# A change to a kernel

A Trainium2 kernel in raw Bass. Each change is traced through the code before it is run; then its result is given, and at the end why.

## The inputs

From the reference program:

~~~python
D_MODEL = 1024
BATCH = 1
SEQ = 256
DEPTH = 2
GRID_W = 64
CTX_LEN = 256
D_FF = 2816
CONV_WIDTH = 31
CONV_PAD = (CONV_WIDTH - 1) // 2
N_Q_HEADS = 16
N_KV_HEADS = 4
HEAD_DIM = 64
WINDOW = 128
BLOCK = 128
ROPE_BASE = 10000.0
NORM_EPS = 1e-6
N_MOD = 9
N_CONV_LAYERS = (DEPTH + 1) // 2
N_ATTN_LAYERS = DEPTH // 2
Q_DIM = N_Q_HEADS * HEAD_DIM
KV_DIM = N_KV_HEADS * HEAD_DIM
N_HEADS = D_MODEL // HEAD_DIM
MOBA_HEADS = N_HEADS // 2
DIL_HEADS = N_HEADS - MOBA_HEADS
MOBA_BLOCK = 256
MOBA_TOPK = 3
MOBA_QCHUNK = 16
DIL_PAIRS = ((128, 1), (512, 4), (2048, 16))
DIL_BLOCK = 128
NSA_HEADS = N_HEADS
NSA_GROUPS = 4
NSA_HPG = NSA_HEADS // NSA_GROUPS
NSA_CMP_LEN = 32
NSA_CMP_STRIDE = 16
NSA_CMP_HIDDEN = 2 * HEAD_DIM
NSA_SEL_BLOCK = 64
NSA_SEL_TOPN = 16
NSA_WINDOW = 512
NSA_WIN_BLOCK = 128
NSA_QCHUNK = 32
NSA_FORCE = 1.0e6
REL_BUCKETS = 32
REL_MAX_DIST = 2048
FFN_HIDDEN = -((-8 * D_MODEL) // (3 * 256)) * 256
PLE_DIM = 256
N_EVEN = (DEPTH + 1) // 2
def setup_inputs(seed=0):
    out = dict(first_inputs(seed))
    for name, value in second_inputs(seed + 1).items():
        if name != "x":
            out[name + "_2"] = value
    return out
def setup_inputs(seed=0):
    import zlib
    import numpy as np
    out = dict(_drawn_inputs(seed))
    spreads = {}
    factors = {'conv_pw1_b': 8.0,
     'conv_dw_b': 5.316,
     'conv_ln_b': 7.179,
     'conv_pw2_b': 4.038,
     'attn_sink': 8.0,
     'norm_mix_2': 8.0,
     'norm_ffn_2': 5.176,
     'norm_ple_2': 200.0,
     'qn_moba_2': 8.0,
     'kn_moba_2': 8.0,
     'qn_dil_2': 8.0,
     'kn_dil_2': 8.0,
     'qn_nsa_2': 8.0,
     'kn_cmp_2': 100.314,
     'kn_slc_2': 8.0,
     'kn_win_2': 8.0,
     'cmp_k_pos_2': 8.0,
     'cmp_k_b1_2': 64.0,
     'cmp_k_b2_2': 187.564,
     'cmp_v_pos_2': 24.371,
     'cmp_v_b1_2': 200.0,
     'cmp_v_b2_2': 64.0}
    for name, (base, spread) in spreads.items():
        noise = np.random.default_rng([zlib.crc32(name.encode()), seed]).standard_normal(out[name].shape)
        drawn = base * np.exp(spread * noise) if base else spread * noise
        out[name] = jnp.asarray(drawn.astype(out[name].dtype))
    for name, factor in factors.items():
        out[name] = (out[name] * factor).astype(out[name].dtype)
    return out
~~~

## The kernel

This version passes the check below. Parts that the changes do not touch are left out, as marked.

~~~python
from contextlib import ExitStack
import numpy as np
import concourse.bass as bass
from concourse import mybir
F32 = mybir.dt.float32
F32R = mybir.dt.float32r
ALU = mybir.AluOpType
ACT = mybir.ActivationFunctionType
AX = mybir.AxisListType
P = 128
D = 1024
DT = D // P
S = 256
# ... lines 14 to 41 left out
def line_tables():
# ... lines 43 to 45 left out
    count = np.zeros(384)
    for window, dil in ((128, 1), (512, 4), (2048, 16)):
        count += (d >= 0) & (d % dil == 0) & (d // dil <= window // dil)
    causal = np.where(d >= 0, 0.0, MASKED)
    dilated = np.where(count > 0, np.log(np.maximum(count, 1)), MASKED)
# ... lines 51 to 63 left out
def small_constants():
    i = np.arange(P)
    ident = np.eye(P)
# ... lines 67 to 76 left out
    return np.concatenate([ident, blocks, np.ones((P, P)), rot, valid.reshape(P, -1), pick], 1).astype(np.float32)
# ... lines 78 to 87 left out
VCOL = {}
# ... lines 89 to 91 left out
    _at += _n
NVEC = _at
NCONST = 4 * P + 2 * NCMP + 4
class Stage:
    def __init__(self, kind, slabs=0, T=S, mod=None, layer=0, ada=0, gate=None, how=None, gain=None, what=None):
        self.kind, self.slabs, self.T, self.mod, self.layer = kind, slabs, T, mod, layer
        self.ada, self.gate, self.how, self.gain, self.what = ada, gate, how, gain, what
        self.late, self.feeds, self.norm, self.both, self.direct = False, None, None, False, False
        self.next_norm, self.carried = None, False
# ... lines 101 to 106 stand in the diff
    home = 0
    for st in plan:
        if st.kind == "norm":
            home = 0 if st.T == 2 * S and plan[plan.index(st) + 1].kind != "qkv" else 48
        st.home = home
        st.g_home = 80 if st.T == 2 * S else 0
def make_plan():
    st = [Stage("start"), Stage("ada", ada=10)]
    both = 2 * S
    for layer in range(2):
        st += [Stage("mods", mod=0, layer=layer, gate=None if layer else False),
               Stage("norm", T=both, how="mod", mod=0)]
        st += ffn_stages(layer, both, ada=18 if layer else 22, mod=0)
# ... lines 120 to 125 left out
        if layer == 0:
            st += [Stage("pw1", 8, T=both), Stage("conv"), Stage("pw2", 4, T=both, mod=1),
                   Stage("mods", mod=2, layer=0, gate=False),
                   Stage("norm", T=both, how="mod", mod=2),
                   Stage("up", 22, T=both, ada=22), Stage("mods", mod=2, layer=0, gate=True),
# ... lines 131 to 150 left out
    for i, norm in enumerate(st):
        if norm.kind == "norm" and norm.how == "gain" and st[i + 1].kind in ("up", "plegate"):
# ... lines 153 to 155 left out
    for i, norm in enumerate(st):
        if norm.kind == "norm" and st[i - 1].kind == "plegate":
            st[i - 1].next_norm, norm.carried = norm, True
# ... lines 159 to 167 left out
def plan_with_counts():
    at = dict(up=0, rs=0, inv=0, direct=0, add=0, n=0, m=0, u=0, h=0, sq=0, sum=0, std=0, g=0, q=0, att=0, qk=0, gp=0, ple=0)
    plan = make_plan()
    made, before = 0, None
    for st in plan:
        st.made = made
        st.add0, st.up0, st.rs0 = at["add"], at["up"], at["rs"]
        st.n0, st.m0, st.g0, st.q0, st.qk0, st.att0 = at["n"], at["m"], at["g"], at["q"], at["qk"], at["att"]
        st.gp0, st.ple0, st.inv0, st.direct0 = at["gp"], at["ple"], at["inv"], at["direct"]
        st.u0, st.h0, st.sq0, st.sum0, st.std0 = at["u"], at["h"], at["sq"], at["sum"], at["std"]
        at["n"] += st.slabs
        groups = dict(up=22, pw1=8, down=4, pw2=4, wo=4, plegate=4, pleproj=2, conv=2)
        at["m"] += st.slabs if st.kind in ("qkv", "qknorm", "nsa", "att") else groups.get(st.kind, 0)
        if st.kind == "up":
            at["g"] += 11
            at["gp"] += 11 if st.late else 0
            at["q"] += st.ada
        elif st.kind == "ada":
            at["q"] += st.ada
        elif st.kind == "norm":
# ... lines 188 to 191 left out
            at["up"] += st.items // 2 if st.shared else 0
# ... lines 193 to 205 left out
        elif st.kind in ("qknorm", "nsa"):
# ... lines 207 to 210 left out
        if st.kind in ("down", "pw2", "wo", "ada"):
# ... lines 212 to 214 left out
        if st.kind in ("norm", "conv"):
            st.summed = st.kind == "norm" and before in ("down", "pw2", "wo", "ada")
            st.summed |= st.carried
# ... lines 218 to 220 left out
        if st.kind not in ("mods", "pleload", "pleproj"):
            before = st.kind
    return plan, at["n"]
# ... lines 224 to 252 left out
def build(nc, slabs_d, x_d, vec_d, const_d, w2_d, tab_d, hot_d, rope_d, mask_d, p_d, out_d, stop_after=None):
    plan, NS = plan_with_counts()
    if stop_after is not None:
        end = plan[stop_after]
        end.kind = "end"
        plan = plan[:stop_after] + [end]
        NS = plan[-2].n0 + plan[-2].slabs + 2
    opening = plan[3]
    lines_d = nc.dram_tensor("lines_dram", (NH, 768), F32, kind="Internal").ap()
    skew_d = nc.dram_tensor("skew_dram", (P, 2 * NH * 384), F32, kind="Internal").ap()
    with ExitStack() as ctx:
        def sb(name, shape, dt=F32, where=ctx):
            return where.enter_context(nc.sbuf_tensor(name, shape, dt))
        def sem(name):
            return ctx.enter_context(nc.semaphore(name))
# ... lines 268 to 282 left out
        eps = sb("eps", [P, 1])
# ... lines 284 to 290 left out
        rs_tok = sb("rs_tok", [P, 4])
# ... lines 292 to 340 left out
        ident = const[:, 0:P]
        headones = const[:, P:2 * P]
        ones = const[:, 2 * P:3 * P]
        rot = const[:, 3 * P:4 * P]
        pick = const[:, NCONST - 4:NCONST]
        valid = const[:, 4 * P:NCONST - 4].rearrange("p (q c) -> p q c", q=2)
        sq = gate_sb
        ub2 = ubuf[:, :, :, :].rearrange("p a s t -> p (a s) t")
        ub = prod[:, :, :].rearrange("p a (b c) -> p (a b) c", c=S)
        acc = ctx.enter_context(nc.psum_tensor("acc", [P, 2, 2, 512], F32))
# ... lines 351 to 356 stand in the diff
        ada_used = sem("ada_used")
        hi_half = sem("hi_half")
        hi_ready = sem("hi_ready")
        lo_half = sem("lo_half")
        lo_ready = sem("lo_ready")
        half_used = sem("half_used")
        slab_used = sem("slab_used")
        acc_free = [sem("acc_free0"), sem("acc_free1")]
        loaded = sem("loaded")
# ... lines 366 to 394 left out
        dve_step = sem("dve_step")
        act_step = sem("act_step")
        lines_ready = sem("lines_ready")
# ... lines 398 to 465 left out
        def conv_out(j):
            e = j - PE_TILES[0]
            return acc[:, e // 2, e % 2, :]
        v_bank = acc[:, 0, 1, :]
        def turn_bank(st, u):
            if st.what == "ab":
                return acc[:, 0, 1, :] if u > 24 and u % 2 else acc[:, 1, 1, :]
            return acc[:, u % 2, 1, :]
        def out_bank(st, pair):
            return acc[:, (pair + st.m0) % 2, 0, :]
        def ada_bank(st, p):
            return B[2 + p % 2] if st.kind == "ada" else B[2]
# ... lines 478 to 487 left out
        def scaled_row(engine, st, k):
# ... lines 489 to 495 left out
            r = sums if st.how == "mod" else rs
            return engine.scalar_tensor_tensor(dst, x[:, c, cols], g, r[:, cols], ALU.mult, ALU.mult)
        @block.sync
        def _(sp):
# ... lines 500 to 524 left out
            for st in plan:
                if st.kind != "up" or not st.ada:
                    continue
                n, a, turns = st.n0, st.q0, st.ada // 2
# ... lines 529 to 553 left out
            nsa = [st for st in plan if st.kind == "nsa"][0]
# ... lines 555 to 558 left out
            x_final(sp, plan[-1])
# ... lines 560 to 562 left out
        def _(pool):
            nc.gpsimd.memset(eps[:, :], EPS).then_inc(eps_ready, 1)
# ... lines 565 to 595 left out
            for st in plan:
# ... lines 597 to 633 left out
        def _(act):
# ... lines 635 to 648 left out
            def preload(func):
                at = next(spares)
                nc.scalar.activation(spare[:, at:at + 1], eps[:, :], func)
# ... lines 652 to 657 left out
            def ada_rows(st, p, i=0):
                swap = st.kind == "ada"
# ... lines 660 to 664 left out
            def squares(st, first, last):
                for c in range(first, last):
                    if c >= 2:
                        act.wait_ge(sum_done, st.sum0 + c - 1)
                    nc.scalar.activation(sq[:, c % 2, 0:st.T], x[:, c, 0:st.T], ACT.Square).then_inc(sq_ready, 1)
            def root(st):
                act.wait_ge(sum_done, st.sum0 + (1 if st.summed else DT))
                if st.late:
                    nc.scalar.activation(rs[:, 0:st.T], sums[:, 0:st.T], ACT.Sqrt, bias=eps[:, 0:1],
# ... lines 674 to 683 stand in the diff
                    if p == 4:
                        root(opening)
                        continue
                    ada_rows(st, p)
                    if p in (1, 2):
                        act.wait_ge(x_landed, 16)
                        for g in (2 * p - 2, 2 * p - 1):
                            act.wait_ge(sq_added, st.add0 + g + 1)
                            nc.scalar.activation(sq[:, :, :], x[:, 2 * g:2 * g + 2, :], ACT.Square)\
                                .then_inc(sq_ready, 1)
            def up_late(st):
                n, m = st.n0, st.m0
                ghi, glo = gated_operand(st)
                with act.Fori(0, 11) as i:
                    nc.scalar.activation(junk_act[:, :], eps[:, :], ACT.Silu)
# ... lines 699 to 705 left out
            def up(st):
# ... lines 707 to 709 left out
                both = st.ada // 2
                ghi, glo = gated_operand(st)
                act.wait_ge(lines_done, 16)
                for first, count, ada in ((0, both, True), (both, 11 - both, False)):
                    if not count:
# ... lines 715 to 717 left out
                    with act.Fori(0, count) as i:
                        nc.scalar.activation(junk_act[:, :], eps[:, :], ACT.Silu)
# ... lines 720 to 722 left out
                        nc.scalar.activation(gate_sb[:, :, 0:st.T], acc[:, m % 2, :, 0:st.T], ACT.Silu)\
                            .then_inc(acc_free[m % 2], 1)
                        if ada:
# ... lines 726 to 730 left out
            def residual(st):
                ks = st.slabs // 4
                hhi, hlo = operand(st.feeds or st)
                def last_squares(m):
                    preload(ACT.Sqrt)
# ... lines 736 to 777 left out
                if st.feeds:
                    preload(ACT.Sqrt)
            def norm(st):
                if st.late:
                    root(st)
                    if plan[plan.index(st) + 1].kind == "plegate":
                        preload(ACT.Sigmoid)
                    return
                if not st.summed:
                    preload(ACT.Sqrt)
# ... lines 788 to 795 left out
                if st.shared:
                    act.wait_ge(rs_spread, st.inv0 + 1)
                    wide = 2 * S if st.both else st.T
                    nc.scalar.activation(rs[:, 0:wide], sums[:, 0:wide], ACT.Copy).then_inc(rs_ready, 1)
                for k in range(st.items):
# ... lines 801 to 808 left out
                    if st.how == "mod":
                        ins = nc.scalar.activation(dst, ub[:, k % 4, :], ACT.Identity,
                                                   bias=mB[:, st.mod, c, s:s + 1])
# ... lines 812 to 816 left out
                    if st is opening and k == 2:
                        ada_rows(plan[1], 4)
                    if st is opening and k in (2, 3, 6, 8):
                        hi(int(k > 5), halves=((0,) if k in (2, 6) else (1,)))
            def first_tap(j):
                w, b = VCOL["dw_w"] + CONV_W * j, VCOL["dw_b"] + j
                nc.scalar.activation(v[:, j, :].rearrange("p (s t) -> p s t", s=2), ub2[:, 2 * j:2 * j + 2, 0:S],
                                     ACT.Identity, bias=vec[:, b:b + 1], scale=vec[:, w:w + 1]).then_inc(tap0_ready, 1)
# ... lines 825 to 829 left out
            def diagonals(b):
# ... lines 831 to 833 left out
                for t in range(BLOCK * b, min(BLOCK * b + BLOCK, CONV_W)):
                    for e in range(len(PE_TILES)):
                        at = CONV_W * e + t
                        nc.scalar.activation(diag_hi[:, t % (2 * BLOCK), e, :], ident, ACT.Copy,
                                             scale=tap_hi[:, at:at + 1].bitcast(F32))
                        ins = nc.scalar.activation(diag_lo[:, t % (2 * BLOCK), e, :], ident, ACT.Copy,
                                                   scale=tap_lo[:, at:at + 1])
                ins.then_inc(diag_ready, 1)
            def pw1(st):
# ... lines 843 to 845 left out
                for i in range(4):
# ... lines 847 to 855 left out
                    for t in range(2):
                        at = VCOL["pw1_b"] + DT + t + 2 * i
                        ins = nc.scalar.activation(gate_sb[:, t, :], acc[:, st.m0 % 2, t, :], ACT.Sigmoid,
                                                   bias=vec[:, at:at + 1])
# ... lines 860 to 864 left out
            def conv(st):
# ... lines 866 to 872 left out
                for j in PE_TILES:
                    ins = nc.scalar.activation(v[:, j, :], conv_out(j), ACT.Identity,
                                               bias=vec[:, VCOL["dw_b"] + j:VCOL["dw_b"] + j + 1])
# ... lines 876 to 882 left out
                preload(ACT.Sqrt)
                act.wait_ge(sum_done, st.sum0 + 8)
                nc.scalar.activation(rs[:, :], sums[:, :], ACT.Sqrt, bias=eps[:, 0:1], scale=1.0 / D)\
                    .then_inc(std_ready, 1)
                preload(ACT.Silu)
                for c in range(DT):
# ... lines 889 to 891 left out
                    step.done(nc.scalar.activation(sq[:, c % 2, :], v[:, c, :], ACT.Silu,
                                                   bias=vec[:, VCOL["ln_b"] + c:VCOL["ln_b"] + c + 1]))
                    nc.scalar.activation(hhi[:, c, :], sq[:, c % 2, :], ACT.Copy).then_inc(h_hi, 1)
            def qkv(st):
                for c in range(6):
                    n, m = st.n0 + c, st.m0 + c
                    act.wait_ge(slab_used, n + 1)
                    a = acc[:, m % 2]
# ... lines 900 to 908 left out
                    if c == 4:
                        copy_k(plan[plan.index(st) + 1])
                        preload(ACT.Exp)
            def qknorm(st):
                n, m = st.n0, st.m0
                with act.Fori(0, st.slabs // 2) as i:
                    for c in range(2):
                        act.wait_ge(slab_used, n + c + 1 + 2 * i)
                        nc.scalar.activation(QK[:, bass.ds(4 * i + 2 * c, 2), :], acc[:, (m + c) % 2, :, 0:S], ACT.Copy)
                        nc.scalar.activation(sq[:, c, :], acc[:, (m + c) % 2, :, 0:S], ACT.Square)\
                            .then_inc(acc_free[(m + c) % 2], 1)
                        hi(n + c + 2, i, 2)
                    for c in range(2):
                        act.wait_ge(sum_done, st.sum0 + c + 1 + 2 * i)
                        act.wait_ge(qk_done, st.qk0 + c + 1 + 2 * i)
                        nc.scalar.activation(prod[:, c, :], B[1 + c][:, :], ACT.Sqrt, bias=eps[:, 0:1],
                                             scale=1.0 / HD).then_inc(std_ready, 1)
            def nsa(st):
                n, m = st.n0, st.m0
                kf = kcmp[:, :, :].rearrange("p a b -> p (a b)")
                def raw_rows(p):
                    act.wait_ge(slab_used, n + p + 1)
                    for half in range(2):
                        for src in range(2):
                            ins = nc.scalar.activation(
                                craw[64 * half:64 * half + 64, p, 2 * src:2 * src + 2, 0:S - 16 * half],
                                acc[64 * src:64 * src + 64, (m + p) % 2, :, 16 * half:S], ACT.Copy)
                    ins.then_inc(acc_free[(m + p) % 2], 1)
                def heads(p):
                    c, j = NSA_HEADS.index(p) % 2, NSA_ROWS[p]
                    act.wait_ge(slab_used, n + p + 1)
                    nc.scalar.activation(QK[:, 2 * j:2 * j + 2, :], acc[:, (m + p) % 2, :, 0:S], ACT.Copy)
                    nc.scalar.activation(sq[:, c, :], acc[:, (m + p) % 2, :, 0:S], ACT.Square)\
                        .then_inc(acc_free[(m + p) % 2], 1)
                def head_root(p):
                    h = NSA_HEADS.index(p)
                    act.wait_ge(sum_done, st.sum0 + h + 1)
                    act.wait_ge(qk_done, st.qk0 + h + 1)
                    nc.scalar.activation(prod[:, h % 2, :], B[1 + h % 2][:, :], ACT.Sqrt, bias=eps[:, 0:1],
                                         scale=1.0 / HD).then_inc(std_ready, 1)
                def hidden(kv):
                    act.wait_ge(hid_done, kv + 1)
                    nc.scalar.activation(hid[:, kv, :, :].rearrange("p a b -> p (a b)"), B[3 * kv][:, 0:64],
                                         ACT.Gelu_apprx_tanh, bias=vec[:, VCOL["cmp_b1"] + kv:VCOL["cmp_b1"] + kv + 1])\
                        .then_inc(hid_ready, 1)
                def value_rows(p):
                    act.wait_ge(slab_used, n + p + 1)
                    nc.scalar.activation(
                        vt[:, 0:1024].rearrange("p (a b) -> p a b", a=2)[:, :, 256 * (p - V0):256 * (p - V0 + 1)],
                        acc[:, (m + p) % 2, :, 0:S], ACT.Copy).then_inc(acc_free[(m + p) % 2], 1)
# ... lines 959 to 973 left out
                step.done(nc.scalar.activation(kf, B[0][:, 64:128], ACT.Identity,
                                               bias=vec[:, VCOL["cmp_k_b2"]:VCOL["cmp_k_b2"] + 1]))
# ... lines 976 to 980 left out
                nc.scalar.activation(kcr[:, :], B[0][:, 128:192], ACT.Sqrt, bias=eps[:, 0:1], scale=1.0 / HD)\
# ... lines 982 to 991 left out
                nc.scalar.activation(gate_rows, acc[0:48, (m + GT) % 2, 0, 0:S], ACT.Sigmoid)\
# ... lines 993 to 995 left out
                nc.scalar.activation(gates[:, :, :], B[3][:, 0:96].rearrange("p (a b) -> p a b", a=2), ACT.Copy)\
# ... lines 997 to 1019 left out
            def att(st):
                A0 = 32 * st.att0
                def exps(u):
# ... lines 1023 to 1025 left out
                    for s in range(2 if st.what == "nsa" else 1):
                        ins = nc.scalar.activation(probs(st, u)[:, keys * s:keys * (s + 1)],
                                                   probs(st, u)[:, keys * s:keys * (s + 1)], ACT.Exp,
                                                   bias=sp[:, 2 + s:3 + s], accum_out=sp[:, 4 + s:5 + s])
                    if st.what == "window":
                        sink = VCOL["sink"] + head_of(u)
                        ins = nc.scalar.activation(sp[:, 6:7], vec[:, sink:sink + 1], ACT.Exp, bias=sp[:, 2:3])
# ... lines 1033 to 1083 left out
            def pleproj(st):
                for half, used in enumerate((half_used, slab_used)):
                    m = st.m0 + half
                    act.wait_ge(used, st.n0 + 1)
                    nc.scalar.activation(pp[:, 4 * half:4 * half + 4, :],
                                         acc[:, m % 2].rearrange("p a (b t) -> p (a b) t", t=S), ACT.Copy)\
                        .then_inc(acc_free[m % 2], 1)
                hi(st.n0 + 2)
            def plegate(st):
# ... lines 1093 to 1096 left out
                for c in range(4):
# ... lines 1098 to 1101 left out
                    if st.next_norm and c == 3:
                        preload(ACT.Sqrt)
# ... lines 1104 to 1107 left out
            run = dict(start=start, ada=ada, up=up, down=residual, pw2=residual, wo=residual, norm=norm, pw1=pw1,
                       conv=conv, qkv=qkv, qknorm=qknorm, nsa=nsa, att=att,
                       pleload=pleload, pleproj=pleproj, plegate=plegate)
            for st in plan:
# ... lines 1112 to 1114 left out
        def _(dve):
# ... lines 1116 to 1126 left out
            def start(st):
                step.done(nc.vector.memset(prod[:, :, :], 0.0))
                for j in range(2):
                    dve.wait_ge(line_pe, j + 1)
                    nc.vector.tensor_copy(lines[:, 384 * j:384 * j + 384], acc[0:NH, 0, j, 0:384])\
                        .then_inc(lines_ready, 1)
                dve.wait_ge(vec_landed, 16)
                for col in (VCOL["qk_gain_ab"], VCOL["qk_gain_nsa"]):
                    nc.vector.tensor_scalar(vec[:, col:col + 4], vec[:, col:col + 4], HD ** -0.5, None, ALU.mult)
# ... lines 1136 to 1139 left out
            def inverse(st):
# ... lines 1141 to 1143 left out
                else:
                    n = 4 if st.both else st.T // P
                    nc.vector.reciprocal(rs_tok[:, 0:n], rs_tok[:, 0:n]).then_inc(inv_ready, 1)
            def ada(st):
# ... lines 1148 to 1152 left out
                mods(plan[2], st.q0 + 8)
                nc.vector.memset(junk[:, :], 0.0).then_inc(mods_read, 1)
            def mods(st, rows=None):
                if st is plan[2] and rows is None:
# ... lines 1157 to 1160 left out
                def sums_of(dst, tile):
                    M = Mod[:, 144 * st.layer + 2 * tile:144 * st.layer + 2 * tile + 2 * DT]
# ... lines 1163 to 1218 left out
            def up_late(st):
                n, m = st.n0, st.m0
                a, b = acc[:, m % 2, :, 0:S], acc[:, (m + 1) % 2, :, 0:S]
# ... lines 1222 to 1242 left out
            def up(st):
# ... lines 1244 to 1246 left out
                both = st.ada // 2
                ghi, glo = gated_operand(st)
                for first, count, ada in ((0, both, True), (both, 11 - both, False)):
                    if not count:
# ... lines 1251 to 1254 left out
                    with dve.Fori(0, count) as i:
# ... lines 1256 to 1260 left out
                        nc.vector.tensor_tensor(prod[:, :, 0:T], gate_sb[:, :, 0:T], acc[:, (m + 1) % 2, :, 0:T],
# ... lines 1262 to 1267 left out
            def residual(st):
# ... lines 1269 to 1283 left out
                def half(i):
                    for c in range(2):
                        m = st.m0 + c
                        for kk in range(ks):
                            n = st.n0 + ks * c + kk
                            last = st.direct and (i, c, kk) == (1, 1, ks - 1)
                            if kk == ks - 1:
# ... lines 1291 to 1293 left out
                                if st.mod is None:
                                    tiles = bass.ds(2 * c + 4 * i, 2)
                                    ins = nc.vector.tensor_tensor(x[:, tiles, 0:S], x[:, tiles, 0:S],
                                                                  acc[:, m % 2, :, 0:S], ALU.add)
                                else:
                                    for t in range(2):
                                        for s in range(st.T // S):
                                            at = bass.ds((2 * c + t) * 2 * S + S * s + i * (8 * S), S)
                                            g = bass.ds(16 * st.mod + 2 * (2 * c + t) + s + 8 * i, 1)
                                            ins = nc.vector.scalar_tensor_tensor(
                                                xf[:, at], acc[:, m % 2, t, S * s:S * s + S], mGf[:, g],
# ... lines 1305 to 1345 left out
            def pw1(st):
# ... lines 1347 to 1353 left out
                for i in range(4):
# ... lines 1355 to 1363 left out
                    for t in range(2):
                        at = VCOL["pw1_b"] + t + 2 * i
                        ins = nc.vector.scalar_tensor_tensor(
                            ub2[:, 2 * t + 4 * i:2 * t + 4 * i + 2, PAD:PAD + S],
                            acc[:, b, t, :].rearrange("p (s t) -> p s t", s=2), vec[:, at:at + 1],
# ... lines 1369 to 1371 left out
            def conv(st):
# ... lines 1373 to 1377 left out
                step.done(nc.vector.tensor_scalar(rs[:, :], B[2][:, :], 1.0 / D, None, ALU.mult))
# ... lines 1379 to 1394 left out
            def qkv(st):
                let_pool_load()
                for c in range(6):
# ... lines 1398 to 1407 left out
                    nc.vector.tensor_tensor(tmp, B[1 + j % 2][:, :].rearrange("p (a b) -> p a b", a=2),
# ... lines 1409 to 1431 left out
            def late_head_norm(i):
                st = [s for s in plan if s.kind == "qknorm"][0]
# ... lines 1434 to 1441 left out
            def nsa(st):
# ... lines 1443 to 1453 left out
                def head_norm(p):
                    h, j = NSA_HEADS.index(p), NSA_ROWS[p]
# ... lines 1456 to 1478 left out
                nc.vector.tensor_tensor(vcmp[:, :, :], B[3][0:16, 0:256].rearrange("p (a b) -> p a b", a=4),
# ... lines 1480 to 1494 left out
                for q, ncol, at in ((0, 7, P + 31), (1, NCMP, 31)):
                    pc = Pc[:, q, :, 0:ncol]
                    for par in range(2):
                        dve.wait_ge(cmp_pe, 4 + 2 * q + par)
                        bank = B[(1, 2, 3, 0)[2 * q + par]]
                        step.done(nc.vector.tensor_tensor(
                            Pc[:, q, par:NH:2, 0:ncol], bank[:, 0:P].rearrange("p (a b) -> p a b", a=8)[:, :, 0:ncol],
# ... lines 1502 to 1514 left out
            def att(st):
# ... lines 1516 to 1526 left out
                def biased(u):
                    q, b, h = rows_of(u), u % 6, head_of(u)
                    keys = 512 if win else P * (q + 1)
                    for v in (u, u + 1):
                        dve.wait_ge(s_ready, A0 + v + 1)
                        dve.wait_ge(t_ready, A0 + v + 1)
                        bias = mask[:, q, :] if win else bt[:, head_of(v), P * (1 - q):S]
                        for s in range(2 if nsa else 1):
                            ins = nc.vector.tensor_tensor_reduce(probs(st, v)[:, keys * s:keys * s + keys],
                                                                 B[v % 4][:, keys * s:keys * s + keys], bias,
# ... lines 1537 to 1601 left out
            def plegate(st):
                dve.wait_ge(rs_ready, st.rs0)
                for c in range(4):
# ... lines 1605 to 1607 left out
                    nc.vector.tensor_tensor(gate, acc[:, m % 2, :, 0:S], across(rs[:, 0:S], 2), ALU.mult)\
# ... lines 1609 to 1615 left out
            run = dict(start=start, ada=ada, mods=mods, up=up, down=residual, pw2=residual, wo=residual, norm=norm,
                       pw1=pw1, conv=conv, qkv=qkv, qknorm=qknorm, nsa=nsa, att=att,
                       pleload=pleload, pleproj=pleproj, plegate=plegate)
            for st in plan:
# ... lines 1620 to 1622 left out
        def _(pe):
# ... lines 1624 to 1635 left out
            def tiles_of(n, m, op, T, i=0, per=0, k0=0, nk=SLAB_K, first=True, last=True, paced=None,
                         mid=None, made_by=None):
                for k in range(nk):
# ... lines 1639 to 1647 left out
                    for t in range(2):
                        a = k * SLAB_N + t * P
                        ins = split_mm(acc[:, m % 2, t, 0:T], w_at(n, a, a + P),
# ... lines 1651 to 1653 left out
            def tokens_of(n, m, op, count, cols=SLAB_N, i=0, per=0, behind_first=None):
                hhi, hlo = op
                for tt in range(count):
                    if tt == 1 and behind_first:
                        behind_first()
                    o = acc[:, m % 2, tt, 0:cols] if count == 2 else \
                        acc[:, m % 2, tt // 2, SLAB_N * (tt % 2):SLAB_N * (tt % 2) + SLAB_N]
                    for k in range(SLAB_K):
                        ks = slice(P * tt, P * tt + P)
                        a = k * SLAB_N
                        if k == SLAB_K // 2:
                            if tt == 0:
                                second_half(n, i, per)
                            if tt == count - 1:
                                ins.then_inc(half_used, 1)
                        nc.tensor.matmul(o, hhi[:, k, ks], whi[:, n % 2, a:a + cols], start=(k == 0), stop=False)
                        nc.tensor.matmul(o, hlo[:, k, ks], whi[:, n % 2, a:a + cols], start=False, stop=False)
# ... lines 1671 to 1676 stand in the diff
                    nc.tensor.matmul(acc[0:NH, 0, j, 0:384], tab[:, :], hot[:, 384 * j:384 * j + 384],
                                     start=True, stop=True).then_inc(line_pe, 1)
                pe.wait_ge(c_ready, 2)
                pe.wait_ge(const_landed, 32)
            def ada_slab(st, a, i=0):
                if 2 <= a < 2 + EXTRA:
                    pe.wait_ge(ada_landed[a - 2], 16)
                    src = ada_raw[:, a - 2, :]
                else:
# ... lines 1686 to 1694 left out
            def ada_turn(q, i, half=0):
                pe.wait_ge(row_ready, q // 2 + 1 + i)
                pair = Mod[:, bass.ds(4 * q + 8 * i, 8)].rearrange("p (a t s) -> p a t s", a=2, t=2)
                for t in range(2):
                    ins = nc.tensor.matmul(pair[:, :, t, :], arow[:, half, P * t:P * t + P], pick, start=True,
                                           stop=True)
                ins.then_inc(row_turned, 1)
            def added_sums(st):
                pe.wait_ge(sq_added, st.add0 + 1)
                for c in range(2):
                    ins = nc.tensor.matmul(sums[:, 0:st.T], ones, prod[:, c, 0:st.T], start=(c == 0), stop=(c == 1))
                ins.then_inc(sum_done, 1)
            def token_sums(st, part, c, first, last):
                tiles = [(j, j) for j in range(st.T // P)]
# ... lines 1709 to 1715 stand in the diff
                pe.wait_ge(sq_ready, st.sq0 - 3 + c)
                for t in range(2):
                    ins = token_sums(st, sq8, 2 * c + t, c == 0 and t == 0, c == 3 and t == 1)
# ... lines 1719 to 1724 stand in the diff
                for c in range(2):
                    ins = token_sums(st, prod, c, c == 0, c == 1 and not st.direct)
                if st.direct:
                    pe.wait_ge(sq_half, st.direct0)
                    token_sums(st, sq, 0, False, False)
                    pe.wait_ge(sq_ready, st.sq0)
                    ins = token_sums(st, sq, 1, False, True)
                ins.then_inc(sum_done, 1)
            def spread(st):
                pe.wait_ge(inv_ready, st.inv0 + 1)
                n = 4 if st.both else st.T // P
                for j in range(n):
                    ins = nc.tensor.matmul(sums[:, P * j:P * j + P], across(rs_tok[:, j], P), ident,
                                           start=(j == 0), stop=(j == n - 1))
                ins.then_inc(rs_spread, 1)
            def ada(st):
                for n in range(st.ada):
# ... lines 1742 to 1747 stand in the diff
                        turned_sums(opening)
# ... lines 1749 to 1754 stand in the diff
                if st.late and plan[plan.index(st) + 1].kind == "up":
                    return
                if st.late:
                    added_sums(st)
                    return
                if st.summed:
                    turned_sums(st)
                else:
# ... lines 1763 to 1769 stand in the diff
                tiles_of(n, m, operand(st), st.T, i, per, paced=st if c == 0 else None).then_inc(slab_used, 1)
            def up_late(st):
                n, m = st.n0, st.m0
                slab_there(n)
                set_free(m)
                tiles_of(n, m, operand(st), S, paced=st, mid=st.norm).then_inc(slab_used, 1)
                half_pair(st, 1, n + 1, m + 1, 0, 2)
                with pe.Fori(0, 10) as i:
                    for c in range(2):
# ... lines 1779 to 1781 left out
            def up(st):
# ... lines 1783 to 1785 left out
                both = st.ada // 2
                for first, count, ada in ((0, both, True), (both, 11 - both, False)):
                    if not count:
                        continue
                    n, m, q = st.n0 + 2 * first, st.m0 + 2 * first, st.q0
                    if n == 0:
# ... lines 1792 to 1798 left out
                        n, m, q, count = n + 2, m + 2, q + 2, count - 1
                    with pe.Fori(0, count) as i:
                        if ada:
                            ada_slab(st, q, i)
                        half_pair(st, 0, n, m, i, 2)
                        if ada:
                            ada_slab(st, q + 1, i)
                        half_pair(st, 1, n + 1, m + 1, i, 2)
                        if ada:
# ... lines 1808 to 1812 left out
            def residual(st):
# ... lines 1814 to 1822 left out
                with pe.Fori(0, 2) as i:
                    for c in range(2):
                        m = st.m0 + c
                        set_free(m, i, 2)
                        for kk in range(ks):
                            n = st.n0 + ks * c + kk
                            slab_there(n, i, 2 * ks)
                            nk = min(SLAB_K, HT - SLAB_K * kk) if ks == 3 else SLAB_K
                            tiles_of(n, m, op, st.T, i, 2 * ks, SLAB_K * kk, nk, kk == 0, kk == ks - 1,
# ... lines 1832 to 1837 stand in the diff
                    taps = range(BLOCK * b, min(BLOCK * b + BLOCK, CONV_W))
                    for e, j in enumerate(PE_TILES):
                        pe.wait_ge(ulo_ready, e + 1)
                        for t in taps:
                            at = t % (2 * BLOCK)
                            ins = split_mm(conv_out(j), (diag_hi[:, at, e, :], diag_lo[:, at, e, :]),
                                           (uhi[:, 2 * e:2 * e + 2, t:t + S], ulo[:, 2 * e:2 * e + 2, t:t + S]),
                                           t == 0, t == CONV_W - 1)
                    ins.then_inc(block_used, 1)
                def mean_of(c, first=False, last=False):
                    return nc.tensor.matmul(B[2][:, :], ones, v[:, c, :], start=first, stop=last)
                m = st.m0 + 2
                pe.wait_ge(conv_dve, CHAIN)
                for j in DVE_EARLY + DVE_LATE:
                    mean_of(j, first=(j == 0))
                pe.wait_ge(acc_free[0], 1 + (m + 1) // 2)
                pe.wait_ge(acc_free[1], 1 + m // 2)
                for j in PE_TILES:
                    ins = mean_of(j, last=(j == PE_TILES[-1]))
                ins.then_inc(mean_done, 1)
                for c in range(DT):
# ... lines 1859 to 1864 stand in the diff
                    pe.wait_ge(acc_free[(st.m0 + j) % 2], freed(st.m0 + j))
                    if j >= 2:
                        pe.wait_ge(rope_done, j - 1)
                    nc.tensor.matmul(B[1 + j % 2][:, :], rot, t, start=True, stop=True).then_inc(rot_done, 1)
                for c in range(6):
                    n, m = st.n0 + c, st.m0 + c
                    slab_there(n)
                    set_free(m)
                    if c < 5:
# ... lines 1874 to 1879 left out
            def qknorm(st):
                n, m = st.n0, st.m0
                with pe.Fori(0, st.slabs // 2) as i:
# ... lines 1883 to 1886 left out
                    for c in range(2):
                        pe.wait_ge(acc_free[(m + c) % 2], freed(m + c) + i)
                        nc.tensor.matmul(B[1 + c][:, :], headones, sq[:, c, :], start=True, stop=True)\
                            .then_inc(sum_done, 1)
            def nsa(st):
# ... lines 1892 to 1898 left out
                def head_sums(p):
                    h = NSA_HEADS.index(p)
                    pe.wait_ge(acc_free[(m + p) % 2], freed(m + p))
                    nc.tensor.matmul(B[1 + h % 2][:, :], headones, sq[:, h % 2, :], start=True, stop=True)\
                        .then_inc(sum_done, 1)
                def hidden(kv):
                    pe.wait_ge(mlp_landed[kv], 16)
                    pe.wait_ge(cmp_dve, kv + 1)
                    for k in range(16):
                        ins = nc.tensor.matmul(B[3 * kv][:, 0:64], mlp[:, kv, P * k:P * k + P], blk[:, kv, k, :],
# ... lines 1909 to 1911 left out
                def gate_tiles():
                    there(GT)
                    for k in range(SLAB_K):
# ... lines 1915 to 1917 left out
                        ins = split_mm(acc[:, (m + GT) % 2, 0, 0:S], w_at(n + GT, k * SLAB_N, k * SLAB_N + P),
# ... lines 1919 to 1930 left out
                nc.tensor.matmul(B[0][:, 64:128], w2[:, 0:P], hid[:, 0, :, :].rearrange("p a b -> p (a b)"),
                                 start=True, stop=True).then_inc(cmp_pe, 1)
                for g in range(NKV):
                    ins = nc.tensor.matmul(B[3][0:16, HD * g:HD * g + HD], hid[:, 1, 2 * (g % 2) + g // 2, :],
# ... lines 1935 to 1938 left out
                nc.tensor.matmul(B[0][:, 128:192], headones, kcsq[:, :], start=True, stop=True).then_inc(cmp_pe, 1)
# ... lines 1940 to 1950 left out
                for q in range(2):
                    ins = nc.tensor.transpose(B[3][:, 48 * q:48 * q + 48], gate_rows[:, P * q:P * q + P],
                                              ident[0:48, 0:48])
                ins.then_inc(gates_turned, 1)
                pe.wait_ge(qk_done, 2 + st.qk0 + 6)
                for q, ncol in ((0, 7), (1, NCMP)):
                    if q:
                        pe.wait_ge(gates_ready, 1)
                    for hh in range(8):
                        for par in range(2):
                            bank = B[(1, 2, 3, 0)[2 * q + par]]
                            rows = slice(64 * par, 64 * par + 64)
                            g = (2 * hh + par) // 4
                            ins = nc.tensor.matmul(bank[:, 16 * hh:16 * hh + ncol], QK[rows, hh, P * q:P * q + P],
# ... lines 1965 to 1969 left out
            def att(st):
# ... lines 1971 to 1981 left out
                def pc_turned(half):
# ... lines 1983 to 1985 left out
                    for g in (2 * half, 2 * half + 1):
                        for q in range(2):
                            at = 2 * P * (g % 2) + P * q
                            ins = nc.tensor.transpose(out_bank(st, 1)[:, at:at + P],
                                                      Pc[:, q, 4 * g:4 * g + 4, :].rearrange("p a b -> p (a b)"), ident)
# ... lines 1991 to 2010 left out
                def scores(u):
# ... lines 2012 to 2018 left out
                    for s in range(2 if nsa else 1):
                        for v in (u, u + 1):
# ... lines 2021 to 2027 left out
                            ins = nc.tensor.matmul(B[v % 4][:, keys * s:keys * s + keys],
# ... lines 2029 to 2031 left out
                def turned(u):
# ... lines 2033 to 2040 left out
                    for j in range(nt):
                        ins = nc.tensor.transpose(turn_bank(st, u)[:, P * j:P * j + P], probs(st, u)[:, P * j:P * j + P], ident)
# ... lines 2043 to 2086 left out
            def pleproj(st):
# ... lines 2088 to 2090 left out
                for half in range(2):
# ... lines 2092 to 2095 left out
                    for j in range(4):
                        for k in range(2):
                            a = (2 * (2 * half + j // 2) + k) * SLAB_N + (j % 2) * P
                            ins = split_mm(acc[:, m % 2, j // 2, S * (j % 2):S * (j % 2) + S], w_at(st.n0, a, a + P),
# ... lines 2100 to 2108 left out
            run = dict(start=start, ada=ada, norm=norm, up=up, pw1=pw1, down=residual, pw2=residual, wo=residual,
                       conv=conv, qkv=qkv, qknorm=qknorm, nsa=nsa, att=att,
                       pleproj=pleproj, plegate=plegate)
            for st in plan:
# ... lines 2113 to 2122 left out
def stream(z):
    out = []
    ada = slabs_of(np.asarray(z["ada_w"][0])) + slabs_of(np.asarray(z["ada_w"][1]))
    def pairs(a, b, extra=0):
        for j, (g, u) in enumerate(zip(slabs_of(a), slabs_of(b))):
            out.extend([ada.pop(0), g, ada.pop(0), u] if j < extra // 2 else [g, u])
# ... lines 2129 to 2131 left out
    for _ in range(10):
        out.append(ada.pop(0))
# ... lines 2134 to 2166 left out
def vectors(z):
# ... lines 2168 to 2184 left out
    return np.concatenate([parts[n] for n, _ in VECTORS], 1)
# ... lines 2186 to 2205 left out
~~~

## The check

Each version is built for the chip and then run in the instruction-level simulator with its race detector on. The run must end, and the outputs must be finite and agree with the reference within bounds. A version can fail by a data race, a semaphore race, a deadlock, NaN or inf, wrong values, a read of memory that it has not written, or a refusal by the build. The simulator fills memory that was never written with NaN and refuses most reads of bytes that still belong to an earlier tile.

## Change 1, to the kernel above

~~~diff
--- before.py
+++ after.py
@@ -101,6 +101,7 @@
         self.home, self.g_home = 0, 0
 def ffn_stages(layer, tokens, ada=0, mod=None):
     return [Stage("up", 22, T=tokens, ada=ada), Stage("down", 12, T=tokens, mod=mod)]
+WIDE = 64
 X_TILES, G_TILES = DT * 2 * S, HT * 2 * S
 ROOM, G_ROOM = 128, 80
 def place_operands(plan):
@@ -351,6 +352,7 @@
         Mod = ctx.enter_context(nc.psum_tensor("Mod", [P, 512], F32))
         B = [Mod] + [ctx.enter_context(nc.psum_tensor(f"bank{i}", [P, 512], F32)) for i in (5, 6, 7)]
         sums = B[1]
+        tok_sums = sums[:, 0:4 * WIDE].rearrange("p (a b) -> p a b", b=WIDE)
         slab_landed = [sem("slab_landed0"), sem("slab_landed1")]
         ada_landed = [sem(f"ada_landed{j}") for j in range(EXTRA)]
         ada_in = [sem("ada_in0"), sem("ada_in1")]
@@ -674,10 +676,10 @@
                                          scale=1.0 / D).then_inc(std_ready, 1)
                     return
                 if st.both:
-                    nc.scalar.activation(rs_tok[:, 2:4], sums[:, 2:4], ACT.Sqrt, bias=eps[:, 0:1],
+                    nc.scalar.activation(rs_tok[:, 2:4], tok_sums[:, 2:4, 0], ACT.Sqrt, bias=eps[:, 0:1],
                                          scale=1.0 / (D * ROOT_EPS * ROOT_EPS))
                 n = st.T // P
-                nc.scalar.activation(rs_tok[:, 0:n], sums[:, 0:n], ACT.Sqrt,
+                nc.scalar.activation(rs_tok[:, 0:n], tok_sums[:, 0:n, 0], ACT.Sqrt,
                                      bias=(eps_sq if st.both else eps)[:, 0:1], scale=1.0 / D).then_inc(std_ready, 1)
             def ada(st):
                 for p in range(st.ada // 2):
@@ -1671,6 +1673,9 @@
                         ins = nc.tensor.matmul(o, hhi[:, k, ks], wlo[:, n % 2, a:a + cols], start=False,
                                                stop=(k == SLAB_K - 1))
                 return ins
+            def stay_busy(count):
+                for _ in range(count):
+                    nc.tensor.matmul(Mod[:, 3 * P:4 * P], ident, ident, start=True, stop=True)
             def start(st):
                 pe.wait_ge(loaded, 32)
                 for j in range(2):
@@ -1709,7 +1714,7 @@
                 if st.both:
                     tiles = [(0, 2), (1, 3), (0, 0), (1, 1), (2, 0), (3, 1)]
                 for at, (j, col) in enumerate(tiles):
-                    ins = nc.tensor.matmul(sums[:, col:col + 1], part[:, c, P * j:P * j + P], ones[:, 0:1],
+                    ins = nc.tensor.matmul(tok_sums[:, col, :], part[:, c, P * j:P * j + P], ones[:, 0:WIDE],
                                            start=first and at == 0, stop=last and at == len(tiles) - 1)
                 return ins
             def pair_sums(st, c):
@@ -1719,6 +1724,7 @@
                 return ins
             def turned_sums(st):
                 if st.carried:
+                    stay_busy(10)
                     pair_sums(st, 3).then_inc(sum_done, 1)
                     return
                 pe.wait_ge(sq_added, st.add0 + 1)
@@ -1742,6 +1748,8 @@
                     if n >= 4 and n % 2 == 0:
                         pe.wait_ge(row_ready, n // 2 - 1)
                     ada_slab(st, n)
+                    if 3 <= n < 7:
+                        stay_busy(4)
                     if n in (2, 4, 6):
                         ada_turn(st.q0 + n - 2, 0, (n - 2) // 2 % 2)
                     if n == 7:
@@ -1749,6 +1757,7 @@
                         ada_turn(st.q0 + 6, 0, 1)
                         spread(opening)
                 pe.wait_ge(lines_ready, 2)
+                stay_busy(12)
             def norm(st):
                 if st is opening:
                     return
@@ -1763,7 +1772,10 @@
                     for c in range(DT):
                         pe.wait_ge(sq_ready, st.sq0 + c + 1)
                         token_sums(st, sq, c % 2, c == 0, c == DT - 1).then_inc(sum_done, 1)
+                stay_busy(6 if st.carried else 3)
                 spread(st)
+                follows = plan[plan.index(st) + 1]
+                stay_busy(4 if follows.ada else 8 if follows.kind == "up" else 11)
             def half_pair(st, c, n, m, i, per):
                 slab_there(n, i, per)
                 set_free(m, i, 2)
@@ -1832,6 +1844,7 @@
                                      paced=st if st.kind == "pw2" and c == 0 else None,
                                      made_by=made_by if c == 0 else None).then_inc(slab_used, 1)
             def conv(st):
+                stay_busy(13)
                 x_final(pe, st)
                 for b in range(BLOCKS):
                     pe.wait_ge(diag_ready, b + 1)
@@ -1859,6 +1872,7 @@
                     pe.wait_ge(sq_ready, st.sq0 + c + 1)
                     nc.tensor.matmul(sums[:, :], ones, sq[:, c % 2, :], start=(c == 0), stop=(c == DT - 1))\
                         .then_inc(sum_done, 1)
+                stay_busy(32)
             def qkv(st):
                 def rotated(j):
                     t = QK[:, 2 * j:2 * j + 2, :] if j < 4 else kraw[:, :, 0:S]
~~~

### Trace

**Step 1, hunks.**
1. `WIDE = 64`: a constant.
2. `tok_sums`: a view of `sums` (B[1]), columns 0:256 as [128, 4, 64].
3. `root`: ACT reads `tok_sums[:, 2:4, 0]` and `[:, 0:n, 0]` into `rs_tok`.
4. `stay_busy(count)`: PE writes `Mod[:, 384:512]` from `ident`, start and stop True, with no wait and no increment.
5. `token_sums`: 64 output columns per tile, moving operand `ones[:, 0:64]`.
6. `turned_sums`: 10 dummies when carried.
7. `ada`: 4 dummies after each of slabs 3 to 6.
8. End of `ada`: 12 dummies after the `lines_ready` wait.
9. `norm`: 3 or 6 dummies before `spread`, then 4, 8 or 11 after.
10. `conv`: 13 before, 32 after.

**Step 2, the view.** 4*64 = 256 fp32 columns = 1024 bytes, inside B[1]'s 2 KiB bank. Slot j starts at column 64j. `tok_sums[:, 2:4, 0]` reads columns 128 and 192; `[:, 0:n, 0]` with n = 4 reads 0, 64, 128, 192. Input [128, n] and output `rs_tok[:, 0:n]` agree. ScalarE may read strided fp32 PSUM. Legal.

**Step 3, does the accumulation survive?** Stationary is `part[:, c, P*j:P*j+P]` (K=128, M=128), moving is `ones[:, 0:64]`, giving [128, 64], with every column equal to the old single column. For `st.both` the order is (0,2), (1,3), (0,0), (1,1), (2,0), (3,1). The first call has start True at slot 2 only. By the Trainium skill's PSUM page that clears the written bits of the whole bank in all four quadrants. Slot 3 then finds clear bits and overwrites, slots 0 and 1 likewise; the later (2,0) and (3,1) add to 0 and 1. Later c values add to all slots. The sums in column 0 of each slot are the old values.

**Step 4, do the wider writes reach a live reader?** Columns 4 to 255 of B[1] are newly written. `scaled_row` reads `sums[:, cols]`, and the ACT Copy reads `sums[:, 0:wide]`, both for ranges that include columns 0:4. The old first write already landed in that footprint and cleared the bank's bits. `spread` waits `inv_ready`, which follows the reciprocal of `rs_tok`, which needs `root`'s read. No new order is needed that the old columns lacked.

**Step 5, are `stay_busy` operands there?** `ident` is `const[:, 0:P]`. PE `start` ends with `pe.wait_ge(const_landed, 32)` before any `ada`. The matmul is 128 by 128 fp32, legal, and 512 bytes in one bank. No unwritten read.

**Step 6, does it damage Mod's data?** `ada_turn` writes `Mod[:, 4q+8i : +8]`; `sums_of` reads `144*layer + ...`, so two layers end at 288 columns. Columns 384:512 are apart. Every turn matmul has start and stop True, so a cleared bit loses no partial sum. `B[0]` is the same bank and serves `nsa` and `att`. In `nsa`, `B[0][:, 64:128]` is single-shot and no `stay_busy` call sits inside `nsa` or `att`. The 32 dummies after `conv` run on PE ahead of those stages. Values are safe.

**Step 7, does a bank conflict arise?** The PSUM page says that TensorE writing and VectorE reading the same bank and quadrant at once is a collision even at disjoint columns. Who reads Mod while dummies run? DVE `ada` runs `mods(plan[2], st.q0 + 8)`, whose `sums_of` takes `M = Mod[:, 144 * st.layer + 2 * tile:...]`, on all 128 partitions. Turns occur at n = 2, 4, 6 (rows 0, 2, 4) and at n = 7 (row 6): four turns, eight slabs, columns 0:32. These are the rows that this `mods` needs.
After the turn at n = 7 PE does `spread(opening)`, `ada_slab` for n = 8 and 9, then `pe.wait_ge(lines_ready, 2)`, then 12 matmuls into Mod.
Does that wait order them after DVE's reads? `lines_ready` is incremented in DVE's `start`, twice (j = 0, 1), ahead of `ada`. It reached 2 before `mods` began. It orders nothing.
Does slab 8 or 9 wait on DVE's `mods`? The printed waits are `row_ready` at n//2 - 1 = 3 for n = 8 and, for both slabs, `ada_landed[a - 2]` in `ada_slab`, and lines 1686 to 1694 are left out. `row_ready` concerns the rows rather than Mod's reader.

**Step 8, is there a signal that Mod has been read?** Yes: after `mods(plan[2], ...)` DVE issues `memset(junk)` with `.then_inc(mods_read, 1)`. Its name and place mark the end of Mod's reads. The remaining rows 8 and 9 belong in columns 32:40, apart from the 0:32 being read, so such a signal is of use chiefly against a same-bank write. The unrolled first trip of `up` (lines 1792 to 1798) is left out, so where PE waits for it is not visible. What is visible is that nothing between turn 4 and `stay_busy(12)` waits for `mods_read`.

**Step 9, the dummies at n = 3 to 6.** They precede the turn of row 6. Whether DVE reads Mod before that turn depends on left-out lines 1148 to 1152 and 1157 to 1160. Between PE instructions matmuls complete in order, so PE against PE is ordered here, where all have K = 128. This closes as far as is printed.

**Step 10, the norm dummies.** In layer 0 the printed part of `make_plan` lists `pw2`, `mods` (mod 2, gate False), `norm`. PE's `turned_sums` waits `sq_added` and the 3 dummies follow. If the squares are added before `mods` runs on DVE, the same conflict is open again; the order of those lines is left out. The dummies after `spread` stand behind `inv_ready`, a DVE increment, which may close them for that stage.

**Step 11, `conv` and deadlock.** The 13 dummies precede `x_final`; the preceding `mods` reads are well before through `pw1`. No new wait or increment exists, so semaphore counts are unchanged and no deadlock can come from this change.

**Step 12, weighing.** Arithmetic, bounds and counts hold. The open place is `stay_busy(12)` at the end of `ada`: PE writes bank Mod while DVE's `mods(plan[2])` reads the same bank, with no printed edge between them, and it comes first in the run. The columns are disjoint, so a detector that compares bytes alone would let it through; the check names bank conflicts. The forecast is a PSUM bank conflict on Mod, with some doubt left for unseen waits.

Verdict before the run: it fails with a data race (chance of passing: 38 in 100).

### Result

The version failed with a data race.

~~~text
PsumBankConflict: PSUM bank conflict (core 0): PE WRITE(Mod) and the earlier DVE READ(Mod) both use PSUM bank 4, partitions 0-31, and nothing orders them: the earlier instruction is DVE instruction #14 and engine PE is only synchronized with DVE instructions through #12.
Prior Instruction I-3100 : DVE TensorTensor wait:S[dve_step]>=4 out=[dt.float32@mA_set:[[48, 128], [1, 16]]] in=[dt.float32@Mod_set+16:[[512, 128], [1, 16]], dt.float32@vec_set+56:[[626, 128], [1, 8], [0, 2]]] op=AluOpType.add  update:S[dve_step]++1
Current Instruction I-6405 :  PE Matmult wait:S[lines_ready]>=2 out=[dt.float32@Mod_set+384:[[512, 128], [1, 128]]] in=[dt.float32@const_set:[[546, 128], [1, 128]], dt.float32@const_set:[[546, 128], [1, 128]]] start_tensor_calc=True stop_tensor_calc=True tile_size=(128, 128) tile_position=(0, 0) 
~~~

## Trying a fix

Step 7 found it: PE's `Mod_set+384` write, behind `lines_ready>=2`, meets DVE #14's `Mod_set+16` read, synchronized only through #12. Step 10's norm dummies may repeat it. `B[3]` is free after `ada_turn` waits `row_ready` 4; slabs 3 to 6 need `Mod`.

~~~diff
--- before.py
+++ after.py
@@ -1674,7 +1674,7 @@
                                                stop=(k == SLAB_K - 1))
                 return ins
-            def stay_busy(count):
+            def stay_busy(count, bank=B[3]):
                 for _ in range(count):
-                    nc.tensor.matmul(Mod[:, 3 * P:4 * P], ident, ident, start=True, stop=True)
+                    nc.tensor.matmul(bank[:, 3 * P:4 * P], ident, ident, start=True, stop=True)
             def start(st):
                 pe.wait_ge(loaded, 32)
@@ -1750,5 +1750,5 @@
                     ada_slab(st, n)
                     if 3 <= n < 7:
-                        stay_busy(4)
+                        stay_busy(4, Mod)
                     if n in (2, 4, 6):
                         ada_turn(st.q0 + n - 2, 0, (n - 2) // 2 % 2)
~~~

The late dummies leave the bank that `mods` reads, so the reported pair disappears, as does any repeat in `norm`. Slabs 8 and 9 use `B[2]`, and `nsa` and `att` rewrite `B[3]` before reading it. No semaphore count or allocation changes. The risk is a left-out reader of `B[3]`, or an unordered last reader from attention; the printed data chain through `wo` makes that unlikely. Chance of passing: 82 in 100.

The patched version passed the check.

The run confirms that the patch cures the reported conflict; it was not run on a chip. It keeps every dummy and adds no wait. "slabs 3 to 6 need `Mod`" is false: no printed line uses `acc[:, 1, 1, :]` during `ada`, so that bank could serve. The `norm` repeat, and ACT being done with `B[3]` at `row_ready` 4, rest on left-out lines. No run tested the `norm` or `conv` moves alone.

## Why change 1 failed

The deciding rule is the Trainium skill's PSUM page's: two engines must be ordered by bank and quadrant, not by address. Before the change, PE's `ada` had no printed write to Mod after its fourth turn, so the reads in `mods(plan[2], ...)` had only the turns to follow.

A chip would be harmed when the accesses overlap: the PSUM page gives `PSUM_COLLISION`, status 1004 and wrong read data (not run).

The trace in hindsight. Step 7 decided it. One sentence of step 12 is false: the check as printed does not name bank conflicts. It lists data races, and the simulator reports the bank conflict as one. The first result settles step 7's doubt about left-out waits, since none covers the reported read, and it shows that disjoint columns do not excuse the pair. Step 9 rested on left-out lines; the patched version passed with the dummies of slabs 3 to 6 still on Mod. Step 10's possible second conflict, at `norm`, was not reached by the failing run; the patched version has no such dummy writes to Mod, as they go to `B[3]`. Step 11's "well before through `pw1`" was a guess for the 13 dummies in `conv`. Step 4's claim that the columns read by `scaled_row` include 0:4 is not shown, since `cols` is set in left-out lines.

To carry over. When filler matmuls are added to keep TensorE busy, list every other engine's reads and writes of the target PSUM bank, in the quadrants written, at each call site, and find what orders each of them before or after the fillers. Check also that TensorE has no accumulation group open there, since a filler with `start=True` clears its written bits. Unused columns of a live bank do not replace that order.
